# A change to a kernel

A Trainium2 kernel in Tile. Each change is traced through the code before it is run; then its result is given, and at the end why.

## The inputs

From the reference program:

~~~python
D_MODEL = 1024
BATCH = 1
SEQ = 256
DEPTH = 2
GRID_W = 64
CTX_LEN = 256
EPS = 1e-6
NEG_INF = -1e30
CHUNK = 128
SGU_GROUPS = 4
SGU_CH = 128
SGU_WIDTH = SGU_GROUPS * SGU_CH
HEAD_DIM = 64
N_Q_HEADS = 8
N_KV_HEADS = 2
Q_PER_KV = N_Q_HEADS // N_KV_HEADS
ATTN_WIDTH = N_Q_HEADS * HEAD_DIM
KV_WIDTH = N_KV_HEADS * HEAD_DIM
WINDOW = 128
ATTN_BLOCK = 128
ATTN_SCALE = HEAD_DIM ** -0.5
ROPE_BASE = 10000.0
ROPE_FREQS = HEAD_DIM // 4
EVEN_SPLITS = (SGU_WIDTH, 2 * SGU_WIDTH, 2 * SGU_WIDTH + ATTN_WIDTH, 2 * SGU_WIDTH + ATTN_WIDTH + KV_WIDTH)
IN_EVEN = 2 * SGU_WIDTH + ATTN_WIDTH + 2 * KV_WIDTH
MIX_EVEN = SGU_WIDTH + ATTN_WIDTH
D_RNN = 1280
LRU_BLOCKS = 10
LRU_BLOCK = D_RNN // LRU_BLOCKS
CONV_W = 4
CONV_LEFT = 2
LRU_C = 8.0
D_FF = 2816
N_EXPERTS = 8
TOP_K = 2
N_EVEN = (DEPTH + 1) // 2
N_ODD = DEPTH // 2
kernel_name = "hybrid_sgu_swa_rglru_moe_dit_block"
~~~

The reference program's inputs, by name, type and shape:

~~~text
x: float32 [1, 256, 1024]
c: float32 [1, 1024]
ctx: float32 [1, 256, 1024]
c_ctx: float32 [1024]
ada_w_e: float32 [1, 1024, 6144]
ada_b_e: float32 [1, 6144]
norm1_e: float32 [1, 1024]
norm2_e: float32 [1, 1024]
w_in_e: float32 [1, 1024, 1792]
sgu_w: float32 [1, 4, 128, 128]
sgu_b: float32 [1, 4, 128]
attn_sink: float32 [1, 8]
w_out_e: float32 [1, 1024, 1024]
ffn_w1: float32 [1, 1024, 2816]
ffn_w3: float32 [1, 1024, 2816]
ffn_w2: float32 [1, 2816, 1024]
ada_w_o: float32 [1, 1024, 6144]
ada_b_o: float32 [1, 6144]
norm1_o: float32 [1, 1024]
norm2_o: float32 [1, 1024]
w_in_o: float32 [1, 1024, 2560]
conv_w: float32 [1, 4, 1280]
conv_b: float32 [1, 1280]
lru_wa: float32 [1, 2, 10, 128, 128]
lru_ba: float32 [1, 2, 1280]
lru_wx: float32 [1, 2, 10, 128, 128]
lru_bx: float32 [1, 2, 1280]
lru_lambda: float32 [1, 2, 1280]
w_out_o: float32 [1, 1280, 1024]
router_w: float32 [1, 1024, 8]
moe_w1: float32 [1, 8, 1024, 2816]
moe_w3: float32 [1, 8, 1024, 2816]
moe_w2: float32 [1, 8, 2816, 1024]
final_norm: float32 [1024]
~~~

## The kernel

This version passes the check below. Parts that the changes do not touch are left out, as marked.

~~~python
import math
from contextlib import ExitStack
import numpy as np
import concourse.bass as bass
import concourse.tile as tile
from concourse import mybir
from concourse._compat import with_exitstack
from concourse.bass import ds
F32 = mybir.dt.float32
F32R = mybir.dt.float32r
I32 = mybir.dt.int32
U32 = mybir.dt.uint32
AF = mybir.ActivationFunctionType
ALU = mybir.AluOpType
AX = mybir.AxisListType
PSUM = bass.MemoryType.PSUM
P = 128
D = 1024
KT = D // P
NT = 4
EPS = 1e-6
D_FF = 2816
D_RNN = 1280
NB = 10
NE = 8
GRID_W = 64
ROPE_FREQS = 16
SWAP16 = [(i + 16) % 32 for i in range(32)]
C_SEL2 = 0
C_SELB = C_SEL2 + 2
C_LT = C_SELB + 256
C_ONE = C_LT + 128
C_SLOT = C_ONE + 128
C_E8 = C_SLOT + 128
C_TOT = C_E8 + 8
C_MASK = C_TOT
C_COS = C_MASK + 256
C_SIN = C_COS + 256
C_ID = C_SIN + 256
C_ALL = C_ID + 128
def shape_constants():
# ... lines 42 to 56 left out
    for p in range(P):
# ... lines 58 to 60 left out
        c[p, C_COS:C_COS + 256] = np.cos(ang)
        c[p, C_SIN:C_SIN + 256] = np.sin(ang) * (1.0 if half else -1.0)
    c[:, C_SLOT:C_SLOT + 128] = i[None, :]
    c[:, C_E8:C_E8 + 8] = np.arange(8)
    return c
class Stream:
    def __init__(self, nc, units, slots, hslots, tag):
        self.nc, self.units, self.slots, self.hslots, self.tag = nc, units, slots, hslots, tag
        self.halves = [(i, j) for i, u in enumerate(units) if u["cut"] for j in range(2)]
        self.n_dma = self.n_split = self.n_used = self.n_get = self.n_half = self.cur = 0
        self.rt, self.hl, self.freed = {}, {}, set()
        self.behind = None
    def pump_dma(self, n=None):
        while self.n_dma < (n or len(self.units)):
            i = self.n_dma
            pool, before = self.slots(i)
            if pool is None or before is not None and before not in self.freed:
                return
            pool, tag = pool
            t = pool.tile([P, 2048], F32, tag=tag, name=f"raw{self.tag}{i}")
            for dst, src in self.units[i]["parts"](t):
                self.nc.sync.dma_start(dst, src)
            self.rt[i] = t
            self.n_dma += 1
    def pump(self):
        self.pump_dma()
        while self.n_split < len(self.halves):
            i, j = self.halves[self.n_split]
            pool, before = self.hslots(self.n_split)
            if i >= self.n_dma or pool is None or before is not None and before >= self.n_used:
                return
            h, l = [pool.tile([P, 1024], F32R, tag=k, name=f"{k}{self.tag}{i}{j}") for k in ("wh", "wl")]
            for hv, lv, src in self.units[i]["cut"](h, l, self.rt[i], j):
                sp = (self.nc.scalar.copy(hv, src),
                      self.nc.vector.tensor_tensor(lv, src, hv.bitcast(F32), op=ALU.subtract))
                if self.behind:
                    self.behind(*sp)
            self.hl[i, j] = (h, l)
            self.n_split += 1
            if j == 1:
                del self.rt[i]
                self.freed.add(i)
                self.pump_dma()
    def get(self, *keys, n=1, pump=True):
        self.n_used += self.cur
        self.cur = n
        if pump:
            self.pump()
        r = []
        for _ in range(n):
            i = self.n_get
            assert self.units[i]["key"] in keys, (self.units[i]["key"], keys)
            r.append(self.hl.pop((i, self.n_half)))
            self.n_half += 1
            if self.n_half == 2:
                self.n_half, self.n_get = 0, i + 1
        return r if n > 1 else r[0]
    def get_raw(self, key):
        i = self.n_get
        assert self.units[i]["key"] == key, (self.units[i]["key"], key)
        self.n_used += self.cur
        self.cur = 0
        self.n_get += 1
        self.pump()
        return self.rt.pop(i)
    def done_raw(self, pump=True):
        self.freed.add(self.n_get - 1)
        self.pump() if pump else self.pump_dma()
def by_rows(h, l, r, j):
    return [(h, l, r[:, 1024 * j:1024 * j + 1024])]
def by_columns(h, l, r, j):
    src = r.rearrange("p (k f) -> p k f", k=8)[:, :, 128 * j:128 * j + 128]
    return [tuple(t.rearrange("p (k f) -> p k f", k=8) for t in (h, l)) + (src,)]
def kunit(key, w, k0, nk, c0, ncol, cut=by_rows):
    def parts(t):
        dst = t[:, :nk * ncol].rearrange("p (k f) -> p k f", k=nk)
        src = w[k0 * P:(k0 + nk) * P, c0:c0 + ncol].rearrange("(k p) f -> p k f", p=P)
        return [(dst, src)]
    return dict(key=key, parts=parts, cut=cut)
def cunit(key, w, c0):
    return kunit(key, w, 0, 8, c0, 256, by_columns)
def views(hl, nk):
    return tuple(t.rearrange("p (k f) -> p k f", k=nk) for t in hl)
@with_exitstack
def tile_block(ctx, tc, a, out):
    nc = tc.nc
    V, S, T = nc.vector, nc.scalar, nc.tensor
    HALF_FF = D_FF // 256
    GW = [512] * 5 + [256]
    units = []
    we, wo = a["ada_w_e"][0], a["ada_w_o"][0]
    def ada_units(name, w, n):
        for u in range(2):
            units.append(kunit((name, n, u), w, 4 * u, 4, 512 * n, 512, None))
    def q_cut(h, l, r, j):
        src = r.rearrange("p (k a h d) -> p k a h d", k=4, a=2, h=4)[:, 2 * j:2 * j + 2]
        hv, lv = [t.rearrange("p (k h a d) -> p k h a d", k=2, h=4, a=2) for t in (h, l)]
        return [(hv[:, :, :, i], lv[:, :, :, i], src[:, :, i]) for i in range(2)]
    def woe_unit(u):
        w = a["w_out_e"][0]
        def parts(t):
            r = []
            for c in range(2):
                for i in range(2):
                    r0 = 512 + 256 * i + 64 * (2 * u + c)
                    r.append((t[64 * i:64 * i + 64, D * c:D * c + D], w[r0:r0 + 64, :]))
            return r
        return dict(key=("woe", 2 + u), parts=parts, cut=by_rows)
    def lru_unit(b):
        def parts(t):
            r = []
            for d in range(2):
                for j, w in enumerate((a["lru_wa"][0], a["lru_wx"][0])):
                    o = 256 * (2 * d + j)
                    r.append((t[:, o:o + 256].rearrange("p (h f) -> p h f", h=2),
                              w[d, 2 * b:2 * b + 2].rearrange("h p f -> p h f")))
            return r
        return dict(key=("lru", b), parts=parts, cut=None)
    def moe_p_units(e, g, w1, w3):
        r = []
        for nm, w in (("m1", w1), ("m3", w3)):
            if GW[g] == 512:
                r += [kunit((nm, e, g, u), w, 4 * u, 4, 512 * g, 512) for u in range(2)]
            else:
                r.append(kunit((nm, e, g, 0), w, 0, 8, 512 * g, 256))
        return r
    def moe_o_units(e, g, w2):
        return [kunit(("m2", e, g, u), w2, 4 * g + 2 * u, 2, 0, D) for u in range(GW[g] // 256)]
    win, wio = a["w_in_e"][0], a["w_in_o"][0]
    f1, f3, f2 = a["ffn_w1"][0], a["ffn_w3"][0], a["ffn_w2"][0]
    m1, m3, m2 = a["moe_w1"][0], a["moe_w3"][0], a["moe_w2"][0]
    e1_units = [kunit(("v", u), win, 4 * u, 4, 512, 512) for u in range(2)]
    e1_units += [cunit(("u", u), win, 256 * u) for u in range(2)]
# ... lines 194 to 198 left out
    for i, un in enumerate(e1_units):
        units.append(un)
        for n in ((1, 3), (4,), (5,), (6,), (7,), (8,), (9,), ())[i]:
            ada_units("ae", we, n)
    units.append(kunit(("woe", 1), a["w_out_e"][0], 2, 2, 0, D))
    units += [woe_unit(u) for u in range(2)]
    for n in (10, 11):
        ada_units("ae", we, n)
    AO = list(range(12))
    for g in range(HALF_FF + 1):
# ... lines 209 to 211 left out
        if g > 0:
            units.append(kunit(("f2", g - 1), f2, 2 * (g - 1), 2, 0, D))
    ada_units("ao", wo, AO[HALF_FF])
    ODD = [("gate", 0), ("gate", 1), ("rec", 0), ("gate", 2), ("lru", 0), ("rec", 1), ("rec", 2), ("lru", 1), ("gate", 3), ("rec", 3), ("lru", 2), ("rec", 4), ("lru", 3), ("gate", 4), ("lru", 4)]
    for k, b in ODD:
        units.append(lru_unit(b) if k == "lru" else cunit((k, b), wio, (D_RNN if k == "rec" else 0) + 256 * b))
    WHOLE = 3
    units += [kunit(("woo", b), a["w_out_o"][0], 2 * b, 2, 0, D, by_rows if b >= WHOLE else None)
              for b in range(NB // 2)]
    n_dense = len(units)
    steps = [(e, g) for e in range(NE) for g in range(6)]
    for k in range(len(steps) + 1):
        if k < len(steps):
            e, g = steps[k]
            units += moe_p_units(e, g, m1[e], m3[e])
        if k > 0:
            e, g = steps[k - 1]
            units += moe_o_units(e, g, m2[e])
    NRAW, NRAW_B = 4, 6
    NRAW_MOE = NRAW + NRAW_B + 1
    HA, HB = 4, 5
    cp = ctx.enter_context(tc.tile_pool(name="const", bufs=1))
    small = ctx.enter_context(tc.tile_pool(name="small", bufs=2))
    rawp = ctx.enter_context(tc.tile_pool(name="raw", bufs=NRAW))
    hlp = ctx.enter_context(tc.tile_pool(name="hl", bufs=HA))
    pp = ctx.enter_context(tc.tile_pool(name="ps", bufs=1, space=PSUM))
    ctr = [0]
    def nm(s):
        ctr[0] += 1
        return f"{s}_{ctr[0]}"
    def bank(tag, bufs):
        return pp.tile([P, 512], F32, tag=tag, bufs=bufs, name=nm(tag))
    def mm():
        return bank("mm", 4)
    def tr():
        return bank("tr", 2)
    def po():
        return bank("po", 2)
    def bcast_row(row, n):
        return bass.AP(tensor=row.tensor, offset=row.offset, ap=[[0, P], [1, n]])
    def mm3(dst, aH, aL, bH, bL, start, stop):
        T.matmul(dst, aH, bH, start=start, stop=False)
        T.matmul(dst, aH, bL, start=False, stop=False)
        return T.matmul(dst, aL, bH, start=False, stop=stop)
    rawB, hlB = [], []
    def slots(i):
        m = i - n_dense
        if m < 0:
            return (rawp, "raw"), i - NRAW if i >= NRAW else None
        q = m % NRAW_MOE
        before = i - NRAW_MOE if m >= NRAW_MOE else None
        if q < NRAW_B:
            return (rawB[0], "raw") if rawB else None, before
        if q < NRAW_B + NRAW:
            return (rawp, "raw"), before if before is not None else n_dense - NRAW + q - NRAW_B
        return (lp, "xn"), before
    h_dense = 2 * sum(u["cut"] is not None for u in units[:n_dense])
    def hslots(x):
        m = x - h_dense
        if m < HA:
            return hlp, x - HA if x >= HA else None
        return (hlp if m % HB < HA else hlB[0] if hlB else None), (x - HB if m >= HB else None)
    def behind(*last):
        def f(*ins):
            for x, y in zip(ins, last):
                tc.add_manual_dep(x.ins, y.ins.name, mybir.DependencyInfo(mybir.DependencyClass.NoSync,
                                                                          mybir.DependencyReason.DATA))
        return f
    st = Stream(nc, units, slots, hslots, "")
    CT = cp.tile([P, C_TOT], F32, name="CT")
    ident = cp.tile([P, P], F32, name="ident")
    VT = cp.tile([P, 3, P], F32, name="VT")
    AB = cp.tile([P, 2, 2, 2, KT], F32, name="AB")
    Xl = cp.tile([P, 2, D], F32, name="Xl")
    gates = {}
    gates["ao", 5, 0] = cp.tile([P, D], F32, name="gate_o5")
    rwA = cp.tile([P, KT, NE], F32, name="rwA")
    lgB, cnt_p = [cp.tile([P, NE], F32, name=k) for k in ("lgB", "cntp")]
    G, M, M1, M2, pos, lg, mx, mf = [cp.tile([P, 2, NE], F32, name=k)
                                     for k in ("G", "M", "M1", "M2", "pos", "lg", "mxr", "mfr")]
    mi = cp.tile([P, 2, NE], U32, name="mir")
    ovf = cp.tile([P, 3, 2, 3], F32, name="ovf")
    ovi = cp.tile([P, 8], I32, name="ovi")
    sp8, nsp8 = [cp.tile([P, 20], F32, name=f"lam{i}") for i in range(2)]
    e8 = CT[:, C_E8:C_E8 + 8]
    lp = ctx.enter_context(tc.tile_pool(name="long", bufs=1))
    def big(tag, shape, dt):
        return lp.tile(shape, dt, tag=tag, name=nm(tag))
    esA = ctx.enter_context(ExitStack())
    cpA = esA.enter_context(tc.tile_pool(name="constA", bufs=1))
    gates["ao", 2, 0] = cpA.tile([P, D], F32, name="gate_o2")
    rw = cpA.tile([P, KT, NE], F32, name="rw")
    esG = esA.enter_context(ExitStack())
    gpE = esG.enter_context(tc.tile_pool(name="gateE", bufs=1))
    Xc = gpE.tile([P, 2, D], F32, name="Xc")
    act = cpA.tile([P, KT, 32], F32, name="act")
    def xt(t):
        return Xl[:, t, :] if t < 2 else Xc[:, t - 2, :]
    def ada_mm(name, n, pump=True):
        p = po()
        for u in range(2):
            w = st.get_raw((name, n, u)).rearrange("p (k f) -> p k f", k=4)
            for g in range(4):
                T.matmul(p[32 * g:32 * g + 32, :], act[:, 4 * u + g, :], w[:, g, :],
                         start=(u == 0), stop=(u == 1))
            st.done_raw(pump)
        s = gpE.tile([P, 512], F32, tag="adas", bufs=2, name=nm("adas"))
        V.tensor_copy(s, p)
        return s
    def ada_fin(name, n, s, streams=(0, 1)):
        layer = 0 if name == "ae" else 1
        sec, half = n // 2, n % 2
        if sec in (2, 5):
            sl = slice(512 * half, 512 * half + 512)
            for s_ in streams:
                g = gates[name, sec, s_]
                p = tr()
                T.matmul(p, CT[:, C_SELB + 128 * s_:C_SELB + 128 * s_ + 128], s, start=True, stop=True)
                V.tensor_tensor(g[:, sl], p, g[:, sl], op=ALU.add)
            return
        p = tr()
        for j in range(4):
            T.matmul(p[:, 2 * j:2 * j + 2], s[:, 128 * j:128 * j + 128], CT[:, C_SEL2:C_SEL2 + 2],
                     start=True, stop=True)
        which, c0 = sec // 3, 4 * half
        bias = VT[:, layer, 8 * sec + c0:8 * sec + c0 + 4]
        pv = p[:, 0:8].rearrange("p (j s) -> p s j", s=2)
        for s_ in range(2):
            if sec % 3 == 0:
                V.tensor_tensor(AB[:, which, s_, 1, c0:c0 + 4], pv[:, s_], bias, op=ALU.add)
            else:
                t = small.tile([P, 4], F32, tag="adat", name=nm("adat"))
# ... lines 344 to 346 left out
    def gate_init(name, sec, streams, after):
        ab = a["ada_b_e" if name == "ae" else "ada_b_o"]
        for s_ in streams:
            if (name, sec, s_) not in gates:
                gates[name, sec, s_] = gpE.tile([P, D], F32, tag="gate", bufs=4, name=nm("gate"))
            g = gates[name, sec, s_]
            V.tensor_copy(g[:, 0:1], after)
            nc.scalar.dma_start(g, bcast_row(ab[0, sec * D:(sec + 1) * D], D))
    def rstd_of(ss, n, scale, tag):
        v, q, r, t = [small.tile([P, n], F32, tag=tag + c, name=nm(tag + c)) for c in "vqrt"]
        V.tensor_scalar(v, ss, scale, EPS, op0=ALU.mult, op1=ALU.add)
        root = S.activation(q, v, AF.Sqrt)
        V.reciprocal(r, q)
        V.tensor_tensor(t, v, r, op=ALU.mult)
        V.tensor_tensor(t, t, r, op=ALU.mult)
        V.tensor_scalar(t, t, -0.5, 1.5, op0=ALU.mult, op1=ALU.add)
        V.tensor_tensor(r, r, t, op=ALU.mult)
        rstd_of.root = root
        return r
    def stat(t, ss, junk):
        S.activation(junk, xt(t), AF.Square, accum_out=ss[:, t:t + 1])
    def new_ss():
        return small.tile([P, NT], F32, tag="ss", name=nm("ss"))
    def scale_rows(s_, ss, xn):
        r = rstd_of(ss[:, 2 * s_:2 * s_ + 2], 2, 1.0 / D, "nr")
        for i in range(2):
            V.tensor_scalar(xn[:, i, :], xt(2 * s_ + i), r[:, i:i + 1], None, op0=ALU.mult)
    def mod_T(xn, s_, which, c2, t):
        p = tr()
        for j in range(2):
            for i in range(2):
                c = 2 * c2 + j
                T.transpose(p[:, 256 * j + 128 * i:256 * j + 128 * i + 128], xn[:, i, c * P:c * P + P], ident)
        for j in range(2):
            c = 2 * c2 + j
            S.activation(t[:, j], p[:, 256 * j:256 * j + 256], AF.Identity,
                         scale=AB[:, which, s_, 0, c:c + 1], bias=AB[:, which, s_, 1, c:c + 1])
    def ht():
        return lp.tile([P, 512], F32, tag="ht", bufs=2, name=nm("ht"))
    def turn_rows(s_, ss, xn):
        scale_rows(s_, ss, xn)
        for c2 in range(KT // 2):
            p = mm()
            for j in range(2):
                for i in range(2):
                    c = 2 * c2 + j
                    T.transpose(p[:, 256 * j + 128 * i:256 * j + 128 * i + 128], xn[:, i, c * P:c * P + P], ident)
            S.copy(xn[:, :, 256 * c2:256 * c2 + 256].rearrange("p i (j f) -> p j i f", j=2),
                   p.rearrange("p (j i f) -> p j i f", j=2, i=2))
    def mod_turned(which, s_, c2, xn, hH, hL):
        t = ht().rearrange("p (j i f) -> p j i f", j=2, i=2)
        for j in range(2):
            c = 2 * c2 + j
            last = S.activation(t[:, j], xn[:, :, c * P:c * P + P], AF.Identity,
                                scale=AB[:, which, s_, 0, c:c + 1], bias=AB[:, which, s_, 1, c:c + 1])
        cs = slice(256 * s_, 256 * s_ + 256)
        t = t.rearrange("p j i f -> p j (i f)")
        hs = hH[:, 2 * c2:2 * c2 + 2, cs]
        V.tensor_copy(hs, t)
        V.tensor_tensor(hL[:, 2 * c2:2 * c2 + 2, cs], t, hs.bitcast(F32), op=ALU.subtract)
        return last
    def norm_s(which, s_, ss, xn, hH, hL):
        with tc.high_priority():
            scale_rows(s_, ss, xn)
            for c2 in range(KT // 2):
                t = ht().rearrange("p (j f) -> p j f", j=2)
                mod_T(xn, s_, which, c2, t)
                cs = slice(256 * s_, 256 * s_ + 256)
                hs = hH[:, 2 * c2:2 * c2 + 2, cs]
                V.tensor_copy(hs, t)
                V.tensor_tensor(hL[:, 2 * c2:2 * c2 + 2, cs], t, hs.bitcast(F32), op=ALU.subtract)
    def h_tiles():
        return big("hH", [P, KT, 512], F32R), big("hL", [P, KT, 512], F32R)
    def ws_pair(key, hH, hL, evac, n=512, apart=False):
        def prod(w, p, ts):
            wH, wL = views(w, 8)
            for k in range(KT):
                mm3(p[:, ts], wH[:, k, :], wL[:, k, :], hH[:, k, ts], hL[:, k, ts], k == 0, k == KT - 1)
# ... lines 425 to 436 left out
    def resid(name, sec, t, half, p):
        sl = slice(512 * half, 512 * half + 512)
        tmp = cpA.tile([P, 512], F32, tag="rtmp", bufs=2, name=nm("rtmp"))
        V.tensor_tensor(tmp, p, gates[name, sec, t // 2][:, sl], op=ALU.mult)
        return V.tensor_tensor(xt(t)[:, sl], xt(t)[:, sl], tmp, op=ALU.add)
    def router():
        def ab_cols(k):
            return AB[:, 1, 0, k, :, None].to_broadcast([P, KT, NE])
        V.tensor_tensor(rwA, rw, ab_cols(0), op=ALU.mult)
        V.tensor_tensor(rw, rw, ab_cols(1), op=ALU.mult)
        p = po()
        for k in range(KT):
            T.matmul(p[:, :NE], CT[:, C_ONE:C_ONE + 128], rw[:, k, :], start=(k == 0), stop=(k == KT - 1))
        V.tensor_copy(lgB, p[:, :NE])
    with ExitStack():
        rows = cpA.tile([P, 3, P], F32, name="rows")
# ... lines 453 to 462 left out
        def load_rows(r0, l, src):
            nc.scalar.dma_start(rows[r0:r0 + src.shape[0], l, :], src)
        def load_mod(l, b, n1, n2):
            load_rows(0, l, a[b][0].rearrange("(r f) -> r f", f=P))
            load_rows(48, l, a[n1][0].rearrange("(r f) -> r f", f=P))
            load_rows(56, l, a[n2][0].rearrange("(r f) -> r f", f=P))
# ... lines 469 to 477 left out
        def late_rows():
            load_mod(1, "ada_b_o", "norm1_o", "norm2_o")
            nc.scalar.dma_start(rw, a["router_w"][0].rearrange("(k p) e -> p k e", p=P))
            load_rows(0, 2, a["conv_w"][0].rearrange("j (r f) -> (j r) f", f=P))
            load_rows(40, 2, a["conv_b"][0].rearrange("(r f) -> r f", f=P))
            load_rows(50, 2, a["lru_ba"][0].rearrange("d (r f) -> (d r) f", f=P))
            load_rows(70, 2, a["lru_bx"][0].rearrange("d (r f) -> (d r) f", f=P))
            load_rows(90, 2, a["lru_lambda"][0].rearrange("d (r f) -> (d r) f", f=P))
        def turn_late_rows():
# ... lines 487 to 491 left out
            e_, s_, q_ = [small.tile([P, 20], F32, tag=f"lamt{i}", bufs=1, name=f"lamt{i}") for i in range(3)]
# ... lines 493 to 508 left out
        pend = []
        def ada_step(n, pump=True):
            s = ada_mm("ae", n, pump)
            if pend:
                ada_fin(*pend.pop())
            pend.append(("ae", n, s))
        with tc.tile_pool(name="e1", bufs=1) as sp:
            vg = sp.tile([P, NT, 512], F32, name="vg")
            uT = sp.tile([P, 4, 512], F32, name="uT")
            xns = [t.rearrange("p a f -> p (a f)").rearrange("p (i f) -> p i f", i=2) for t in (vg, uT)]
            ss = new_ss()
            def turn(s_):
                for t in range(2 * s_, 2 * s_ + 2):
                    stat(t, ss, xns[s_][:, t % 2, :])
                turn_rows(s_, ss, xns[s_])
# ... lines 524 to 526 left out
            def ada_half(i):
                for n in (i, 2 + i):
                    ada_step(n, i == 1)
                ada_fin(*pend.pop())
            def prod_v(u, w, ts):
                wH, wL = views(w, 2)
                for t in ts:
                    tk = slice(P * t, P * t + P)
                    for k in range(2):
                        mm3(pv[t], hH[:, 2 * u + k, tk], hL[:, 2 * u + k, tk], wH[:, k, :], wL[:, k, :],
                            u == 0 and k == 0, u == 3 and k == 1)
            def mods(s_, *cs):
                for c2 in cs:
                    mod_turned(0, s_, c2, xns[s_], hH, hL)
# ... lines 541 to 561 left out
            CE = sp.tile([P, C_ID - C_TOT], F32, name="CE")
            nc.scalar.dma_start(CE, a["shape_consts"][:, C_TOT:C_ID])
            cos, sin = CE[:, C_COS - C_TOT:C_COS - C_TOT + 256], CE[:, C_SIN - C_TOT:C_SIN - C_TOT + 256]
            sw = sp.tile([P, 4, P], F32, name="sw")
            nc.scalar.dma_start(sw, a["sgu_w"][0].rearrange("g p q -> p g q"))
            sb = sp.tile([P, 4, P], F32, name="sb")
            nc.scalar.dma_start(sb.rearrange("p g q -> p (g q)"), bcast_row(a["sgu_b"][0], 512))
            sk = sp.tile([P, 8], F32, name="sk")
            nc.scalar.dma_start(sk, bcast_row(a["attn_sink"][0], 8))
            nsk = sp.tile([P, 8], F32, name="nsk")
# ... lines 572 to 577 left out
                def ev(j, p, u=u):
                    S.activation(uT[:, 2 * u + j, :], p, AF.Gelu_apprx_tanh)
                ws_pair(("u", u), hH, hL, ev)
                ada_step(5 + u)
            mv = sp.tile([P, 16, 2], F32, name="mv")
            for t in range(NT):
                for g in range(4):
                    bs = small.tile([P, 6], F32, tag="bs", name=nm("bs"))
# ... lines 586 to 593 left out
            def rope(dst, p):
                sh = sp.tile([P, 256], F32, tag="rsh", bufs=2, name=nm("rsh"))
                V.stream_shuffle(sh, p[:, 0:256], SWAP16)
                V.tensor_tensor(dst[:, 0:256], p[:, 0:256], cos, op=ALU.mult)
                V.tensor_tensor(sh, sh, sin, op=ALU.mult)
                V.tensor_tensor(dst[:, 0:256], dst[:, 0:256], sh, op=ALU.add)
                S.copy(dst[:, 256:512], p[:, 256:512])
            kT = sp.tile([P, 512], F32, name="kT")
            vT = sp.tile([P, 512], F32, tag="pt", bufs=5, name="vT")
            def ev(j, p):
                if j == 0:
                    rope(kT, p)
                else:
                    S.copy(vT, p)
# ... lines 608 to 624 left out
            vv = sp.tile([P, NT, P], F32, name="vv")
# ... lines 626 to 629 left out
            swT = sp.tile([P, 4, P], F32, name="swT")
# ... lines 631 to 637 left out
            def sgu(g):
                p = po()
                for t in range(NT):
                    T.matmul(p[:, P * t:P * t + P], vg[:, t, P * g:P * g + P], swT[:, g, :], start=True, stop=True)
                m = ht().rearrange("p (t f) -> p t f", t=NT)
                V.tensor_tensor(m, p.rearrange("p (t f) -> p t f", t=NT),
                                sb[:, g, None, :].to_broadcast([P, NT, P]), op=ALU.add)
                mf = m.rearrange("p t f -> p (t f)")
                V.tensor_tensor(mf, mf, uT[:, g, :], op=ALU.mult)
                V.tensor_copy(xH[:, g, :], mf)
                V.tensor_tensor(xL[:, g, :], mf, xH[:, g, :].bitcast(F32), op=ALU.subtract)
            combos = [(c, i, t) for c in range(4) for i in range(2) for t in range(NT)]
            sc_t, pr_t, pt_t, ob = {}, {}, {}, {}
            def scores(j):
                c, i, t = combos[j]
                rw = slice(64 * i, 64 * i + 64)
                k0 = 0 if t < 2 else 256
                n = 512 - k0
                p = mm()
                T.matmul(p[:, :n], qT[rw, c, P * t:P * t + P], kT[rw, k0:512], start=True, stop=(t >= 2))
                if t < 2:
                    off = P - P * t
                    T.matmul(p[:, off:off + P], ident, CE[:, P * t:P * t + P],
                             start=False, stop=True)
                sc_t[j] = p
            def soft(j):
# ... lines 664 to 667 left out
                mx = small.tile([P, 4], F32, tag="mx", bufs=4, name=nm("mx"))
                V.tensor_reduce(mx[:, 0:1], p[:, :n], axis=AX.X, op=ALU.max)
                V.tensor_scalar(mx[:, 1:2], mx[:, 0:1], -0.125, nsk[:, h:h + 1], op0=ALU.mult, op1=ALU.min)
                pr = sp.tile([P, 512], F32, tag="pt", bufs=5, name=nm("pr"))
# ... lines 672 to 677 left out
            def ptrans(j):
                nb = 4 if combos[j][2] < 2 else 2
                pr = pr_t.pop(j)
                p = tr()
                for b in range(nb):
                    T.transpose(p[:, P * b:P * b + P], pr[:, P * b:P * b + P], ident)
                pt = sp.tile([P, 512], F32, tag="pt", bufs=5, name=nm("pt"))
                S.copy(pt[:, :P * nb], p[:, :P * nb])
                pt_t[j] = pt
# ... lines 687 to 700 left out
            NCB = len(combos)
# ... lines 702 to 713 left out
            def woe(k, t, h, w):
                tk, cs = slice(P * t, P * t + P), slice(512 * h, 512 * h + 512)
                mm3(accs[t, h], xH[:, k, tk], xL[:, k, tk], w[0][:, cs], w[1][:, cs], k == 0, k == KT - 1)
# ... lines 717 to 736 left out
        with tc.tile_pool(name="ffn", bufs=1) as sp:
            acc = sp.tile([P, NT, D], F32, name="facc")
            gs = {}
            def ffn_p(g):
                gH = sp.tile([P, 2, 512], F32R, tag="gH", bufs=2, name=nm("gH"))
                gL = sp.tile([P, 2, 512], F32R, tag="gL", bufs=2, name=nm("gL"))
                gs[g] = gH, gL
                s1 = {}
                def ev1(j, p):
                    s1[j] = sp.tile([P, 512], F32, tag="s1", bufs=3, name=nm("s1"))
                    S.activation(s1[j], p, AF.Silu)
                def ev3(j, p):
                    V.tensor_tensor(s1[j], s1[j], p, op=ALU.mult)
                    S.copy(gH[:, j, :], s1[j])
                    V.tensor_tensor(gL[:, j, :], s1[j], gH[:, j, :].bitcast(F32), op=ALU.subtract)
# ... lines 752 to 797 left out
        with tc.tile_pool(name="odd", bufs=1) as sp:
            gT = sp.tile([P, NB, 256], F32, name="gT")
            hs = sp.tile([P, NB, 256], F32, name="hs")
            def col(i):
                return VT[:, 2, i:i + 1]
            def gate(b):
                def ev_gate(j, p):
                    if b < 3:
                        S.activation(gT[:, 2 * b + j, :], p[:, :256], AF.Gelu_apprx_tanh)
                    else:
                        S.copy(gT[:, 2 * b + j, :], p[:, :256])
                ws_pair(("gate", b), hH, hL, ev_gate, n=256)
            tfs = {}
            def rec(b):
                def ev_rec(j, p):
                    blk = 2 * b + j
                    pv = p.rearrange("p (s f) -> p s f", s=2)
                    tf = sp.tile([P, 2, 256], F32, tag="tf", bufs=4, name=nm("tf"))
                    S.activation(tf, pv, AF.Identity, scale=col(20 + blk), bias=col(40 + blk))
                    for i, o in ((0, -2), (1, -1), (3, 1)):
                        lo, hi = max(0, -o), 256 - max(0, o)
                        V.scalar_tensor_tensor(tf[:, :, lo:hi], pv[:, :, lo + o:hi + o], col(10 * i + blk),
                                               tf[:, :, lo:hi], op0=ALU.mult, op1=ALU.add)
                    tfs[b, j] = tf.rearrange("p s f -> p (s f)")
                ws_pair(("rec", b), hH, hL, ev_rec)
            parts = {}
            def c20(t, b, j, d):
                i = 10 * d + 2 * b + j
                return t[:, i:i + 1]
            def halves(k):
                return [sp.tile([P, 2, 512], F32, tag="rz", bufs=10, name=nm(k)) for _ in range(2)]
            def lru_gates(b):
                w = st.get_raw(("lru", b))[:, :1024].rearrange("p (d w h f) -> p d w h f", d=2, w=2, h=2)
                if b % 2 == 0:
                    t = big("xn", [P, 4, 512], F32)
                    R = [t[:, 0:2], t[:, 2:4]]
                else:
                    R = halves("R")
                I = halves("I")
# ... lines 837 to 846 left out
                Z = halves("Z")
# ... lines 848 to 852 left out
            def lru_decay(b):
                R, I, Z = parts[b]
                for j in range(2):
                    for d in range(2):
                        A_ = R[j][:, d, :]
                        last = S.activation(A_, A_, AF.Exp, scale=c20(nsp8, b, j, d))
                    for d in range(2):
                        sq = ht()
                        V.tensor_tensor(sq, R[j][:, d], R[j][:, d], op=ALU.mult)
                        V.scalar_tensor_tensor(Z[j][:, d], sq, 1.0, Z[j][:, d], op0=ALU.add, op1=ALU.mult)
                return last
            def lru_scan(b):
                R, I, Z = parts.pop(b)
# ... lines 866 to 878 left out
            def in_turn(f, b):
                with ExitStack() as es:
                    if tail[0] is not None:
                        es.enter_context(tc.issue_after(tail[0].ins))
                    tail[0] = f(b)
            def lru(b):
                lru_gates(b)
                lru_decay(b)
                lru_scan(b)
# ... lines 888 to 928 left out
            with tc.issue_after(last_g.ins):
                S.activation(small.tile([P, 1], F32, tag="warm", name="warm"), CT[:, C_ONE:C_ONE + 1], AF.Sqrt)
            rr, sqs = {}, {}
            for t in range(2):
                sqs[t] = sq = small.tile([P, 2], F32, tag="sq", name=nm("sq"))
# ... lines 934 to 957 left out
        hlB.append(ctx.enter_context(tc.tile_pool(name="hlB", bufs=HB - HA)))
        moe = ctx.enter_context(tc.tile_pool(name="moe", bufs=1))
        rawB.append(ctx.enter_context(tc.tile_pool(name="rawB", bufs=NRAW_B)))
# ... lines 961 to 963 left out
        LL = big("hL", [P, 4096], F32R)
# ... lines 965 to 967 left out
        def put_disp(d, pr, i):
            for j in range(2):
                e = 2 * pr + j
                r = V.tensor_scalar(d[:, i, P * j:P * j + P], slot, pos[:, i, e:e + 1], M[:, i, e:e + 1],
                                    op0=ALU.is_equal, op1=ALU.mult)
            return r
        def make_disp(pr):
            dsp[pr] = d = moe.tile([P, 2, 256], F32R, tag="disp", bufs=2, name=nm("disp"))
            for i in range(2):
                put_disp(d, pr, i)
        def route_rest():
            d = moe.tile([P, 4, 2], F32, name="dr")
            V.tensor_tensor(d[:, 0], mx[:, :, 1], mx[:, :, 0], op=ALU.subtract)
            S.activation(d[:, 1], d[:, 0], AF.Exp)
            V.tensor_scalar(d[:, 2], d[:, 1], 1.0, None, op0=ALU.add)
# ... lines 983 to 992 left out
            ov, rk, hit, jk = [moe.tile([P, NE], F32, name=k) for k in ("ov", "rk", "hit", "jk")]
# ... lines 994 to 997 left out
            cnt = moe.tile([P, 8], F32, name="cnt")
# ... lines 999 to 1009 left out
        def gather(dst_key, dsp, n):
            tH = moe.tile([P, KT, 256], F32R, tag="xTH", name=nm("xTH"))
            tL = LL[:, 0:2048].rearrange("p (k f) -> p k f", k=KT)
            done = []
            for c2 in range(KT // 2):
                p = tr() if dst_key or c2 < 2 else po()
                for j in range(2):
                    cs = slice(P * (2 * c2 + j), P * (2 * c2 + j) + P)
                    for i in range(2):
                        T.matmul(p[:, 256 * j:256 * j + n], h2H[:, i, cs], dsp(i), start=(i == 0), stop=False)
                        T.matmul(p[:, 256 * j:256 * j + n], h2L[:, i, cs], dsp(i), start=False, stop=(i == 1))
                js = slice(2 * c2, 2 * c2 + 2)
                tm = ht().rearrange("p (j f) -> p j f", j=2)[:, :, :n]
                for j in range(2):
                    c = 2 * c2 + j
                    x = S.activation(tm[:, j], p[:, 256 * j:256 * j + n], AF.Identity,
                                     scale=AB[:, 1, 0, 0, c:c + 1], bias=AB[:, 1, 0, 1, c:c + 1])
                if dst_key == 0:
                    V.tensor_copy(tH[:, js, :n], tm)
                else:
                    S.copy(tH[:, js, :n], tm)
                y = V.tensor_tensor(tL[:, js, :n], tm, tH[:, js, :n].bitcast(F32), op=ALU.subtract)
                done.append((x, y))
            xT[dst_key] = tH, tL
            return done
        def turn_disp(dsp):
            dst = moe.tile([P, 256], F32R, tag="dispT", bufs=3, name=nm("dispT"))
            p = tr()
            for i in range(2):
                T.transpose(p[:, P * i:P * i + P], dsp(i).bitcast(F32), ident)
            S.copy(dst, p[:, :256])
            return dst
        def moe_p(s_, e, g, x, c0):
            xh, xl = x
            w = GW[g]
            p1, p3 = mm(), mm()
            nk = 1024 // w
            for name, p in (("m1", p1), ("m3", p3)):
                for u in range(8 // nk):
                    wH, wL = views(s_.get((name, e, g, u // 2)), nk)
                    for k in range(nk):
                        kk = nk * u + k
                        mm3(p[:, :w], xh[:, kk, c0:c0 + P], xl[:, kk, c0:c0 + P], wH[:, k, :], wL[:, k, :],
                            kk == 0, kk == 7)
            s1 = ht()
            S.activation(s1[:, :w], p1[:, :w], AF.Silu)
            V.tensor_tensor(s1[:, :w], s1[:, :w], p3[:, :w], op=ALU.mult)
            return s1
        def moe_t(key, g, s1):
            w = GW[g]
            p = tr()
            for j in range(w // P):
                T.transpose(p[:, P * j:P * j + P], s1[:, P * j:P * j + P], ident)
            gH = moe.tile([P, 512], F32R, tag="mgH", bufs=2, name=nm("mgH"))
            gL = moe.tile([P, 512], F32R, tag="mgL", bufs=2, name=nm("mgL"))
            S.copy(gH[:, :w], p[:, :w])
            V.tensor_tensor(gL[:, :w], p[:, :w], gH[:, :w].bitcast(F32), op=ALU.subtract)
            gTs[key] = gH, gL
        def moe_o(s_, e, g, key):
            if g == 0:
                yo[e] = po(), po()
            gH, gL = gTs.pop(key)
            for k in range(GW[g] // P):
                wH, wL = s_.get(("m2", e, g, k // 2))
                js = slice(P * k, P * k + P)
                for h in range(2):
                    cs = slice(512 * h, 512 * h + 512)
                    last = mm3(yo[e][h], gH[:, js], gL[:, js], wH[:, cs], wL[:, cs],
                               g == 0 and k == 0, g == 5 and k == 1)
            return last
        def moe_y(e):
            yh, yl = [LL[:, 2048 + D * i:2048 + D * i + D].rearrange("p (h f) -> p h f", h=2) for i in range(2)]
            for h in range(2):
                y = ht()
                V.tensor_tensor(y, yo[e][h], gates["ao", 5, 0][:, 512 * h:512 * h + 512], op=ALU.mult)
                S.copy(yh[:, h], y)
                V.tensor_tensor(yl[:, h], y, yh[:, h].bitcast(F32), op=ALU.subtract)
            yHL[e] = yh, yl
        def combine(e, dT, gate):
            yh, yl = yHL.pop(e)
            for i in range(2):
                for h in range(2):
                    p = tr()
                    T.matmul(p, dT[:, P * i:P * i + P], yh[:, h], start=True, stop=False)
                    T.matmul(p, dT[:, P * i:P * i + P], yl[:, h], start=False, stop=True)
                    dst = Xl[:, i, 512 * h:512 * h + 512]
                    V.scalar_tensor_tensor(dst, p, gate(i), dst, op0=ALU.mult, op1=ALU.add)
        def gather_pair(pr):
            d = dsp.pop(pr)
            done = gather(2 * pr, lambda i: d[:, i, :], 256)
            xT[2 * pr + 1] = xT[2 * pr]
            for j in range(2):
                dTs[2 * pr + j] = turn_disp(lambda i: d[:, i, P * j:P * j + P])
            return done
        d0 = moe.tile([P, 2, 256], F32R, tag="disp", bufs=2, name="disp0")
        dsp[0] = d0
        last = last_m
        for t in range(2):
            with tc.issue_after(rstd_of.root.ins):
                last_h = S.activation(h2H[:, t], Xl[:, t, :], AF.Copy, scale=rr[t])
            p = po()
            if t == 1:
                T.matmul(p[:, 0:NE], one, M[:, 0, :], start=True, stop=False)
            T.matmul(p[:, 0:NE], lt, M[:, t, :], start=(t == 0), stop=True)
            with tc.issue_after(last.ins):
                V.tensor_copy(pos[:, t, :], p[:, 0:NE])
                last = put_disp(d0, 0, t)
            with tc.issue_after(last.ins):
                last_l = last = V.scalar_tensor_tensor(h2L[:, t], Xl[:, t, :], rr[t], h2H[:, t].bitcast(F32),
                                              op0=ALU.mult, op1=ALU.subtract)
        st.behind = behind(last_h, last_l)
        st.pump()
        done = gather_pair(0)
        hi.close()
        st.behind = behind(*done[1])
        st.pump()
        with tc.issue_after(done[-1][1].ins):
            route_rest()
            make_disp(1)
        for k in range(len(steps) + 2):
            if k < len(steps):
                e, g = steps[k]
                s1 = moe_p(st, e, g, xT[e], P * (e % 2))
                st.behind = None
                if e % 2 == 1 and g == 5 and e + 1 < NE:
                    gather_pair(e // 2 + 1)
                    if e // 2 + 2 < NE // 2:
                        make_disp(e // 2 + 2)
            if k >= 2 and steps[k - 2][1] == 5:
                ee = steps[k - 2][0]
                combine(ee, dTs.pop(ee), lambda i, ee=ee: G[:, i, ee:ee + 1])
            if 1 <= k <= len(steps):
                last_t = moe_o(st, *steps[k - 1], steps[k - 1])
                if steps[k - 1][1] == 5:
                    moe_y(steps[k - 1][0])
            if k < len(steps):
                with tc.issue_after(last_t.ins):
                    moe_t(steps[k], g, s1)
    def overflow(j):
        if j == 3:
            return
        n = nc.values_load(ovi[0:1, j:j + 1], min_val=0, max_val=1)
        with tc.If(n > 0):
            e = nc.sync.value_load(ovi[0:1, 4 + j:5 + j], min_val=0, max_val=NE - 1)
            key = ("o", j)
            w1, w3, w2 = [w[ds(e, 1)].rearrange("o p f -> (o p) f") for w in (m1, m3, m2)]
            un = []
            for g in range(6):
                un += moe_p_units(key, g, w1, w3) + moe_o_units(key, g, w2)
            so = Stream(nc, un, lambda i: ((rawp, "raw"), i - NRAW if i >= NRAW else None),
                        lambda i: (hlp, i - HA if i >= HA else None), f"o{j}")
            with ExitStack():
                pj = small.tile([P, 2], F32, tag="pj", name=nm("pj"))
                V.tensor_scalar(pj, ovf[:, j, :, 0], -float(P), None, op0=ALU.add)
                d = moe.tile([P, 2, 256], F32R, tag="disp", bufs=2, name=nm("disp"))
                for i in range(2):
                    V.tensor_scalar(d[:, i, 0:P], slot, pj[:, i:i + 1], ovf[:, j, i, 1:2],
                                    op0=ALU.is_equal, op1=ALU.mult)
                gather(key, lambda i: d[:, i, 0:P], P)
                dT = turn_disp(lambda i: d[:, i, 0:P])
                for g in range(6):
                    s1 = moe_p(so, key, g, xT[key], 0)
                    moe_t((key, g), g, s1)
                    moe_o(so, key, g, (key, g))
                moe_y(key)
                combine(key, dT, lambda i: ovf[:, j, i, 2:3])
            overflow(j + 1)
    overflow(0)
    with ExitStack():
        fn = moe.tile([P, D], F32, tag="xTH", name="fn")
        nc.sync.dma_start(fn, bcast_row(a["final_norm"], D))
        for t in range(2):
            sq = small.tile([P, 2], F32, tag="sq", name=nm("sq"))
            for h in range(2):
                S.activation(ht(), Xl[:, t, 512 * h:512 * h + 512], AF.Square, accum_out=sq[:, h:h + 1])
            V.tensor_tensor(sq[:, 0:1], sq[:, 0:1], sq[:, 1:2], op=ALU.add)
            r = rstd_of(sq[:, 0:1], 1, 1.0 / D, "n1")
# ... lines 1187 to 1190 left out
_INS = ["x", "c", "ctx", "c_ctx", "ada_w_e", "ada_b_e", "norm1_e", "norm2_e", "w_in_e", "sgu_w", "sgu_b",
# ... lines 1192 to 1194 left out
def kernel(**inputs):
    import concourse.bacc as _bacc
    from concourse.bass_utils import run_bass_kernel_spmd as _run
    nc = _bacc.Bacc("TRN2", target_bir_lowering=False, num_devices=1)
    arrays, args = {}, {}
    feed = {name: np.ascontiguousarray(inputs[name]) for name in _INS}
    feed["shape_consts"] = shape_constants()
    for name, v in feed.items():
        arrays[f"in_{name}_dram"] = v
        args[name] = nc.dram_tensor(f"in_{name}_dram", v.shape, mybir.dt.from_np(v.dtype), kind="ExternalInput").ap()
    out = nc.dram_tensor("out_0_dram", (1, 256, D), F32, kind="ExternalOutput").ap()
    with tile.TileContext(nc) as tc:
        tile_block(tc, args, out)
    r = _run(nc, [arrays], core_ids=[0])
    return r.results[0]["out_0_dram"]
~~~

## The check

Each version is built for the chip and then run in the instruction-level simulator with its race detector on. The run must end, and the outputs must be finite and agree with the reference within bounds. A version can fail by a data race, a semaphore race, a deadlock, NaN or inf, wrong values, a read of memory that it has not written, or a refusal by the build. The simulator fills memory that was never written with NaN and refuses most reads of bytes that still belong to an earlier tile. Tile gives a tile its slot at its first write; tiles of one tag take their slots in the order in which the code first writes them, while other ready work may be reordered; a deadlock over slots is found when the kernel is built. The race detector takes semaphore waits and drains, with what follows from them, as order. Queue order serves between TensorE's matmuls and transposes, except in the row-tile case below; on another engine it does not order a compute instruction's write after an earlier compute instruction's read, whatever the distance. It also counts as data races, when nothing orders them, two engines on one PSUM bank and 32-partition quadrant, reads included; two matmuls from different row tiles of one tiling mode into one bank and quadrant; and two Pool instructions in which different Q7 cores both read or both write the same 16 partitions, the cores being counted from each operand's start partition. A wait on an engine's compute instruction covers its earlier compute instructions. Most reads of SBUF or PSUM bytes last written under another tensor's name are refused, padding included.

## Change 1, to the kernel above

~~~diff
--- before.py
+++ after.py
@@ -70,6 +70,17 @@
         self.n_dma = self.n_split = self.n_used = self.n_get = self.n_half = self.cur = 0
         self.rt, self.hl, self.freed = {}, {}, set()
         self.behind = None
+        self.todo, self.last = [], None
+    def later(self, n, f):
+        self.todo.append([n, f])
+    def run_todo(self, tc, all_=False):
+        for x in self.todo:
+            x[0] -= 1
+        now = [f for n, f in self.todo if n <= 0 or all_]
+        self.todo = [] if all_ else [x for x in self.todo if x[0] > 0]
+        for f in now:
+            with tc.issue_after(self.last[0].ins), tc.issue_after(self.last[1].ins):
+                f()
     def pump_dma(self, n=None):
         while self.n_dma < (n or len(self.units)):
             i = self.n_dma
@@ -93,6 +104,7 @@
             for hv, lv, src in self.units[i]["cut"](h, l, self.rt[i], j):
                 sp = (self.nc.scalar.copy(hv, src),
                       self.nc.vector.tensor_tensor(lv, src, hv.bitcast(F32), op=ALU.subtract))
+                self.last = sp
                 if self.behind:
                     self.behind(*sp)
             self.hl[i, j] = (h, l)
@@ -106,6 +118,8 @@
         self.cur = n
         if pump:
             self.pump()
+        if self.todo:
+            self.run_todo(self.tc)
         r = []
         for _ in range(n):
             i = self.n_get
@@ -278,6 +292,7 @@
                                                                           mybir.DependencyReason.DATA))
         return f
     st = Stream(nc, units, slots, hslots, "")
+    st.tc = tc
     CT = cp.tile([P, C_TOT], F32, name="CT")
     ident = cp.tile([P, P], F32, name="ident")
     VT = cp.tile([P, 3, P], F32, name="VT")
@@ -1044,6 +1059,7 @@
             w = GW[g]
             p1, p3 = mm(), mm()
             nk = 1024 // w
+            s1 = ht()
             for name, p in (("m1", p1), ("m3", p3)):
                 for u in range(8 // nk):
                     wH, wL = views(s_.get((name, e, g, u // 2)), nk)
@@ -1051,19 +1067,22 @@
                         kk = nk * u + k
                         mm3(p[:, :w], xh[:, kk, c0:c0 + P], xl[:, kk, c0:c0 + P], wH[:, k, :], wL[:, k, :],
                             kk == 0, kk == 7)
-            s1 = ht()
-            S.activation(s1[:, :w], p1[:, :w], AF.Silu)
-            V.tensor_tensor(s1[:, :w], s1[:, :w], p3[:, :w], op=ALU.mult)
+                if name == "m1":
+                    s_.later(1, lambda: S.activation(s1[:, :w], p1[:, :w], AF.Silu))
+                else:
+                    s_.later(1, lambda: V.tensor_tensor(s1[:, :w], s1[:, :w], p3[:, :w], op=ALU.mult))
             return s1
-        def moe_t(key, g, s1):
+        def moe_t(s_, key, g, s1):
             w = GW[g]
             p = tr()
             for j in range(w // P):
                 T.transpose(p[:, P * j:P * j + P], s1[:, P * j:P * j + P], ident)
             gH = moe.tile([P, 512], F32R, tag="mgH", bufs=2, name=nm("mgH"))
             gL = moe.tile([P, 512], F32R, tag="mgL", bufs=2, name=nm("mgL"))
-            S.copy(gH[:, :w], p[:, :w])
-            V.tensor_tensor(gL[:, :w], p[:, :w], gH[:, :w].bitcast(F32), op=ALU.subtract)
+            def evac():
+                S.copy(gH[:, :w], p[:, :w])
+                V.tensor_tensor(gL[:, :w], p[:, :w], gH[:, :w].bitcast(F32), op=ALU.subtract)
+            s_.later(2, evac)
             gTs[key] = gH, gL
         def moe_o(s_, e, g, key):
             if g == 0:
@@ -1143,8 +1162,12 @@
                 if steps[k - 1][1] == 5:
                     moe_y(steps[k - 1][0])
             if k < len(steps):
+                if k == 0:
+                    st.run_todo(tc, True)
                 with tc.issue_after(last_t.ins):
-                    moe_t(steps[k], g, s1)
+                    moe_t(st, steps[k], g, s1)
+                if k == len(steps) - 1:
+                    st.run_todo(tc, True)
     def overflow(j):
         if j == 3:
             return
@@ -1158,6 +1181,7 @@
                 un += moe_p_units(key, g, w1, w3) + moe_o_units(key, g, w2)
             so = Stream(nc, un, lambda i: ((rawp, "raw"), i - NRAW if i >= NRAW else None),
                         lambda i: (hlp, i - HA if i >= HA else None), f"o{j}")
+            so.tc = tc
             with ExitStack():
                 pj = small.tile([P, 2], F32, tag="pj", name=nm("pj"))
                 V.tensor_scalar(pj, ovf[:, j, :, 0], -float(P), None, op0=ALU.add)
@@ -1169,7 +1193,9 @@
                 dT = turn_disp(lambda i: d[:, i, 0:P])
                 for g in range(6):
                     s1 = moe_p(so, key, g, xT[key], 0)
-                    moe_t((key, g), g, s1)
+                    so.run_todo(tc, True)
+                    moe_t(so, (key, g), g, s1)
+                    so.run_todo(tc, True)
                     moe_o(so, key, g, (key, g))
                 moe_y(key)
                 combine(key, dT, lambda i: ovf[:, j, i, 2:3])
~~~

### Trace

1. Hunks in order.
 - `Stream.__init__` gains `todo` and `last`. `later` appends `[n, f]`. `run_todo` counts down and runs closures inside two `tc.issue_after` blocks.
 - `pump` records `self.last = sp`, the newest ACT/DVE split pair (tags wh, wl).
 - `get` runs `run_todo(self.tc)` after the pump.
 - `st.tc = tc`.
 - `moe_p` moves `s1 = ht()` (tag ht, 2 slots) up and defers Silu (reads p1) and the multiply (reads p3), both in tag mm, 4 banks.
 - `moe_t` gains `s_` and defers the two evacuations of its tr bank (2 banks) into mgH/mgL (2 slots each).
 - The main loop drains at k = 0 before `moe_t` and at k = 47 after it.
 - `overflow` sets `so.tc` and drains twice per g.

2. Trip k = 0, e = 0, g = 0, w = 512: nk = 2, so each of m1 and m3 makes 4 gets, one half each. Todo is empty during m1. After m1, `s_.later(1, lambda: S.activation(...))` is queued. The first m3 get lowers it to 0, and Silu writes s1 before any other use of s1. After m3 the multiply is queued with count 1. `moe_o` does not run at k = 0, so no get follows. Does `moe_t` then transpose an unmultiplied s1? `st.run_todo(tc, True)` under `if k == 0` comes first and runs the multiply. The transposes are traced after it. Evac(0) is queued with count 2.

3. Trip k = 1, g = 1. The first m1 get lowers evac(0) to 1, and the second lowers it to 0 and runs it, so gH and gL of step 0 are written there. Silu(1) runs at the first m3 get. The multiply is queued after m3. `moe_o(st, *steps[0], steps[0])` pops gTs; its first get occurs before its first `mm3`, and the multiply(1) runs there. gH was written during m1, ahead of the matmuls that read it. `moe_t(1)` then transposes a finished s1.

4. Short group, g = 5, w = 256: nk = 4, `range(8 // nk)` gives 2 gets per matrix. Evac of the preceding step needs two gets, and m1 has exactly two, so it runs at the second one. Silu is queued after that and runs at m3's first get. Next, `moe_o` of step g = 4 makes 4 gets. At the following k, `moe_o` of g = 5 makes 2 gets, and the multiply needs only one. Every count is met before its reader is traced.

5. Last trips. At k = 47, evac(46) runs in `moe_p(47)`, multiply(47) at the first get of `moe_o(46)`, then `moe_t(47)` queues evac(47) and `if k == len(steps) - 1` drains it. At k = 48 `moe_o(47)` finds gH and gL written and todo empty. At k = 49 only `combine` runs. Nothing is left queued on `st`.

6. Do the closures capture the wrong objects? The lambdas use `s1`, `p1`, `p3`, `w`, and `evac` uses `gH`, `gL`, `p`, `w`; all are locals of one call and are not rebound within it. The loop variables `p` and `name` in `moe_p` are not captured. For `moe_t`, `p = tr()` is bound once. Late binding does no harm here.

7. Is `self.last` None when a closure runs? For `st`, splits of the dense part and `st.pump()` come long before. For `so`, the first `get` calls `pump`: `slots` returns rawp with `before` None for i < 4, and `hslots` returns hlp for the first 4 halves, so pairs are split and `last` is set. Both elements are instruction wrappers on ACT and DVE, the same kind that `behind(*sp)` reads with `.ins`. The edge applies to instructions on the matching engine only, so Silu follows the ACT copy and the multiply follows the DVE subtract.

8. Can these edges close a cycle? At the get that runs Silu, the newest split x has `before` = x − 5 < n_used, so it waits at most for matmuls of the half just consumed, the last m1 half. Silu needs those same matmuls, and they need neither Silu nor the split. For the multiply the newest split waits at most for the last m3 half, again a producer of the multiply. For evac the newest split waits for the first m1 half of the next step; that half writes p1 in an mm bank freed by an older Silu and multiply. With p1, p3 per step and 4 banks, step k reuses banks of step k − 2, whose multiply was traced in iteration k − 2. Every edge points to earlier-traced work.

9. Slots of ht. Order of first writes: s1(k) at the first m3 get, then possibly 4 `tm` tiles from `gather_pair` (odd e, g = 5), or 2 `y` tiles from `moe_y`, then s1(k + 1). s1(k) is held across the `gather_pair` in both versions, because its transposes come after. The added delay moves only the multiply behind the gather in the trace. Could a `tm` tile wait for s1's release, and s1's multiply wait for that gather? The multiply needs p3 and the split pair. The split pair needs hl slots and raw data, and raw slots need earlier splits; none reads `tm`. The remaining slot cycles through `tm`, each released by its own copy and subtract. The early `s1 = ht()` call takes no slot, since the slot is given at Silu.

10. Slots of tr. Evac(k) now holds one of 2 tr banks from `moe_t(k)` to the second m1 get of k + 1. Uses in between: none, because `gather_pair`, `turn_disp` and `combine` come after `moe_p` in the iteration. Evac has been traced by then, so no new tr tile is first written while an untraced reader holds an older one. mgH/mgL: gH(k) is first written in iteration k + 1's `moe_p`, read by `moe_o(k)` in that iteration; gH(k + 1) follows an iteration later, within 2 slots.

11. Data hazards. `gL` reads `gH` and the same PSUM bank as the ACT copy; the DVE read depends on gH, so the two engines do not meet on that bank. `V.tensor_tensor(s1, s1, p3)` has one PSUM input and an SBUF output, legal under the Trainium skill's PSUM rule of at most one PSUM tensor input. Matmuls of m3 write p3 while Silu reads p1: separate tiles, hence separate banks. Does `gather_pair` overwrite xT before m3 has read it? Its writes to xTH and LL are traced after those matmuls, so the dependencies order them. Parts of `gather` and `route_rest` are left out; they do not bear on the queue.

12. Overflow, one g: the gets of m1 and m3 run Silu; `so.run_todo(tc, True)` runs the multiply before `moe_t`, and a second drain runs evac before `moe_o`. No closure crosses to the next g or out of the `tc.If`. All `moe_t` callers pass the new first argument. `so.last` lies inside the same block as the closures that use it.

13. Weighing: no read precedes its write in the trace, and no count misses its consumer on the first, middle, short or last trip. The riskiest new access is the transpose of s1 in `moe_t`, dependent on the deferred multiply; it is closed by the first get in `moe_o`, and for k = 0 by `st.run_todo(tc, True)`. The residual risk is a scheduling cycle over ht or hl slots from the extra edges, which steps 8 and 9 do not find. The forecast is a pass.

Verdict before the run: it passes the check (chance of passing: 87 in 100).

### Result

The version passed the check.

## Why change 1 passed

A near version read memory that it had not written, or went out of bounds:

~~~text
RuntimeError: Attempt to read data for sbuf tensor mgH_1137_13389 (id: 2266) accessed memory that's potentially conflicting with
  - mgH_1125_13147 (line 1080, id: 2224)
~~~

From that version to this one:

~~~diff
--- before.py
+++ after.py
@@ -1163,6 +1163,10 @@
                     moe_y(steps[k - 1][0])
             if k < len(steps):
+                if k == 0:
+                    st.run_todo(tc, True)
                 with tc.issue_after(last_t.ins):
                     moe_t(st, steps[k], g, s1)
+                if k == len(steps) - 1:
+                    st.run_todo(tc, True)
     def overflow(j):
         if j == 3:
~~~

The weakest place is the end of the loop, where no later `moe_p` supplies gets. `moe_t(st, steps[k], g, s1)` only queues the evacuation with `s_.later(2, evac)`. In mid loop the next step's m1 phase makes at least two gets (4 for w = 512, 2 for w = 256), so gH and gL are written before `moe_o` reads them. For steps[47] the next gets are the two in its own `moe_o`. The first lowers the count only from 2 to 1, and `mm3` then reads an unwritten gH. The drain under `if k == len(steps) - 1` writes it first.

The near version lacked the drains. Its message names a read of `mgH_1137_13389` against `mgH_1125_13147`. One step draws six names (two mm, one ht, one tr, mgH, mgL), so 12 apart is two steps. With `bufs=2` that is likely the tile of steps[45] in the slot meant for steps[47].

The drain under `if k == 0` prevents another fault: `moe_o` does not run there, so the multiply would be traced after the transposes of s1. That would give wrong values; not run in isolation.

The deciding rule, that most reads of bytes which a tile has not yet written and which still belong to an earlier tile are refused, comes from the check; the counts come from the code.

On a chip. No chip run of this version is shown, and a pass in the simulator leaves that open.

The trace in hindsight. The forecast was right. Step 5 decided it: "`moe_t(47)` queues evac(47) and `if k == len(steps) - 1` drains it". Step 2 settled k = 0, and steps 3 and 4 the middle and short trips; their get counts recount correctly.

Step 10 is false in "gH(k) is first written in iteration k + 1's `moe_p`": for k = 47 no such `moe_p` exists, and the drain writes it in iteration 47. Two slots still suffice.

Step 13 ranked the s1 transposes as riskiest; the near run was stopped by the gH read instead. Step 8's count of 5 fits `st` only; `so` uses `HA`, 4. Step 11 is false in saying that parts of `gather` are left out: `gather` is printed whole, and only `route_rest` has lines left out; nothing hangs on it. The pass settles the doubt in steps 8 and 9: the build found no slot cycle. No step rested on left-out lines.

To carry over. When work is deferred by a count of later calls, count the calls left before its reader on the first and last trips, where the neighbouring stage that normally supplies them does not run.
